# A change to a kernel

A Trainium2 kernel in Tile. Each change is traced through the code before it is run; then its result is given, and at the end why.

## The inputs

From the reference program:

~~~python
D_MODEL = 1024
BATCH = 1
SEQ = 256
DEPTH = 2
N_A_LAYERS = DEPTH // 2
N_B_LAYERS = DEPTH - N_A_LAYERS
LRU_WIDTH = D_MODEL
LRU_HEADS = 8
LRU_BLOCK = LRU_WIDTH // LRU_HEADS
CONV_WIDTH = 4
LRU_C = 8.0
ATTN_HEADS = 16
ATTN_HEAD_DIM = 64
ATTN_WIDTH = ATTN_HEADS * ATTN_HEAD_DIM
Q_BLOCK = 128
PEER_HEADS = 8
PEER_NKEYS = 128
PEER_EXPERTS = PEER_NKEYS * PEER_NKEYS
PEER_TOPK = 16
PEER_QDIM = 256
PEER_HALF = PEER_QDIM // 2
PEER_CHUNK = 128
PLE_DIM = 256
EPS = 1e-6
kernel_name = 'yoco_rglru_stickbreak_peer'
_drawn_inputs = setup_inputs
def setup_inputs(seed: int = 0) -> dict:
    key = jax.random.key(seed)
    ks = jax.random.split(key, 28)
    nrm = jax.random.normal
    f32 = jnp.float32
    a8 = jax.random.uniform(ks[9], (N_A_LAYERS, LRU_WIDTH), f32, 0.9, 0.999)
    a0 = a8 ** (1.0 / LRU_C)
    return {
        'x': nrm(ks[0], (BATCH, SEQ, D_MODEL), f32),
        'p': nrm(ks[1], (DEPTH, BATCH, SEQ, PLE_DIM), f32),
        'norm_mix': 1.0 + 0.02 * nrm(ks[2], (DEPTH, D_MODEL), f32),
        'a_w_in': nrm(ks[3], (N_A_LAYERS, D_MODEL, 2 * LRU_WIDTH), f32) * D_MODEL ** -0.5,
        'a_conv_w': nrm(ks[4], (N_A_LAYERS, CONV_WIDTH, LRU_WIDTH), f32) * CONV_WIDTH ** -0.5,
        'a_conv_b': 0.02 * nrm(ks[5], (N_A_LAYERS, LRU_WIDTH), f32),
        'a_w_r': nrm(ks[6], (N_A_LAYERS, LRU_HEADS, LRU_BLOCK, LRU_BLOCK), f32) * LRU_BLOCK ** -0.5,
        'a_w_i': nrm(ks[7], (N_A_LAYERS, LRU_HEADS, LRU_BLOCK, LRU_BLOCK), f32) * LRU_BLOCK ** -0.5,
        'a_b_r': 0.02 * nrm(ks[8], (N_A_LAYERS, LRU_WIDTH), f32),
        'a_b_i': 0.02 * nrm(ks[10], (N_A_LAYERS, LRU_WIDTH), f32),
        'a_lambda': jnp.log(a0) - jnp.log1p(-a0),
        'a_w_out': nrm(ks[11], (N_A_LAYERS, LRU_WIDTH, D_MODEL), f32) * LRU_WIDTH ** -0.5,
        'kv_norm': 1.0 + 0.02 * nrm(ks[12], (D_MODEL,), f32),
        'w_kv': nrm(ks[13], (D_MODEL, 2 * ATTN_WIDTH), f32) * D_MODEL ** -0.5,
        'b_w_q': nrm(ks[14], (N_B_LAYERS, D_MODEL, ATTN_WIDTH), f32) * D_MODEL ** -0.5,
        'b_w_o': nrm(ks[15], (N_B_LAYERS, ATTN_WIDTH, D_MODEL), f32) * ATTN_WIDTH ** -0.5,
        'norm_ffn': 1.0 + 0.02 * nrm(ks[16], (DEPTH, D_MODEL), f32),
        'peer_w_q': nrm(ks[17], (DEPTH, D_MODEL, PEER_HEADS * PEER_QDIM), f32) * D_MODEL ** -0.5,
        'peer_sub_keys': nrm(ks[18], (DEPTH, PEER_HEADS, 2, PEER_NKEYS, PEER_HALF), f32) * PEER_HALF ** -0.5,
        'peer_u': nrm(ks[19], (DEPTH, PEER_EXPERTS, D_MODEL), f32) * D_MODEL ** -0.5,
        'peer_v': nrm(ks[20], (DEPTH, PEER_EXPERTS, D_MODEL), f32) * (PEER_HEADS * PEER_TOPK) ** -0.5,
        'norm_ple': 1.0 + 0.02 * nrm(ks[21], (DEPTH, D_MODEL), f32),
        'ple_w_gate': nrm(ks[22], (DEPTH, D_MODEL, D_MODEL), f32) * D_MODEL ** -0.5,
        'ple_w_proj': nrm(ks[23], (DEPTH, PLE_DIM, D_MODEL), f32) * PLE_DIM ** -0.5,
        'final_norm': 1.0 + 0.02 * nrm(ks[24], (D_MODEL,), f32),
    }
def setup_inputs(seed=0):
    import zlib
    import numpy as np
    out = dict(_drawn_inputs(seed))
    spreads = {}
    factors = {'norm_mix': 5.044,
     'a_b_r': 8.0,
     'a_b_i': 8.0,
     'kv_norm': 5.493,
     'norm_ffn': 29.029,
     'norm_ple': 200.0,
     'final_norm': 23.282}
    for name, (base, spread) in spreads.items():
        noise = np.random.default_rng([zlib.crc32(name.encode()), seed]).standard_normal(out[name].shape)
        drawn = base * np.exp(spread * noise) if base else spread * noise
        out[name] = __import__('jax').numpy.asarray(drawn.astype(out[name].dtype))
    for name, factor in factors.items():
        out[name] = (out[name] * factor).astype(out[name].dtype)
    return out
~~~

## The kernel

This version passes the check below. Parts that the changes do not touch are left out, as marked.

~~~python
from contextlib import ExitStack
import concourse.bass as bass
import concourse.tile as tile
from concourse import mybir
from concourse._compat import with_exitstack
from concourse.masks import make_identity
F32 = mybir.dt.float32
F32R = mybir.dt.float32r
BF16 = mybir.dt.bfloat16
I32 = mybir.dt.int32
U32 = mybir.dt.uint32
AF = mybir.ActivationFunctionType
ALU = mybir.AluOpType
AX = mybir.AxisListType
PSUM = bass.MemoryType.PSUM
DRAM = bass.MemoryType.DRAM
P = 128
D = 1024
C = D // P
T = 256
DEPTH = 2
NK = 128
K = 16
HEADS = 8
TS = 128
QT = 4
NQ = (T - TS) // QT
PIECES = 16
EPS = 1e-6
LOWEST = -3.0e38
MASKED = -1.0e30
VECS = ["norm_mix0", "norm_mix1", "conv_w0", "conv_w1", "conv_w2", "conv_w3", "conv_b",
        "b_r", "b_i", "lam", "kv_norm", "norm_ffn0", "norm_ffn1", "norm_ple0", "norm_ple1",
        "final_norm"]
class Columns:
    def __init__(self, tiles):
        self.tiles = tiles
    def __getitem__(self, key):
        n = D // len(self.tiles)
        k = key[1].start // n
        return self.tiles[k][:, key[1].start - k * n:key[1].stop - k * n]
class Trunk:
    def __init__(self, ctx, tc, a):
        self.ctx, self.tc, self.nc, self.a = ctx, tc, tc.nc, a
        nc = self.nc
        self.const = ctx.enter_context(tc.tile_pool(name="const", bufs=1))
        self.hid = ctx.enter_context(tc.tile_pool(name="hid", bufs=1))
        self.raws = ctx.enter_context(tc.tile_pool(name="raws", bufs=3))
        self.halves = ctx.enter_context(tc.tile_pool(name="halves", bufs=3))
        self.small = ctx.enter_context(tc.tile_pool(name="small", bufs=1))
        self.dram = ctx.enter_context(tc.tile_pool(name="dram", bufs=1, space=DRAM))
        self.ps_acc = ctx.enter_context(tc.tile_pool(name="ps_acc", bufs=1, space=PSUM))
        self.ps_lin = ctx.enter_context(tc.tile_pool(name="ps_lin", bufs=2, space=PSUM))
        self.ps_misc = ctx.enter_context(tc.tile_pool(name="ps_misc", bufs=2, space=PSUM))
# ... lines 55 to 57 left out
        self.vec = c.tile([P, len(VECS), C], F32, name="vec")
        self.h = self.row_of(self.hid, "h")
        nc.sync.dma_start(self.vec, a["vecs"])
        self.ready = {}
        self.asked, self.cleared = [0] * DEPTH, [0] * DEPTH
        self.head = ExitStack()
        pool = self.head.enter_context(tc.tile_pool(name="head", bufs=1, side="right", reuse_waits="tile"))
        raw = [pool.tile([P, D // 2], F32, name=f"raw{k}") for k in range(2)]
# ... lines 66 to 74 left out
        self.mean = c.tile([P, 1], F32, name="mean")
        nc.vector.memset(self.mean, 1.0 / D)
        self.eps = c.tile([P, 1], F32, name="eps")
        nc.vector.memset(self.eps, EPS)
        self.least = c.tile([P, 1], F32, name="least")
        nc.vector.memset(self.least, 1.3e-35)
        self.ident = c.tile([P, P], F32, name="ident")
        make_identity(nc, self.ident)
        self.iota = c.tile([P, K], BF16, name="iota")
        nc.gpsimd.iota(self.iota, pattern=[[1, K]], base=0, channel_multiplier=0,
                       allow_small_or_imprecise_dtypes=True)
        self.pos = c.tile([P, 2], F32, name="pos")
        nc.gpsimd.iota(self.pos, pattern=[[P, 2]], base=0, channel_multiplier=1,
                       allow_small_or_imprecise_dtypes=True)
        self.ints = c.tile([P, NK], F32, name="ints")
        nc.gpsimd.iota(self.ints, pattern=[[1, NK]], base=0, channel_multiplier=0,
                       allow_small_or_imprecise_dtypes=True)
        self.zero = c.tile([P, 128], F32, name="zero")
        nc.vector.memset(self.zero, 0.0)
        self.G = [self.dram.tile([NK * NK * TS, 1], F32, name=f"G{l}") for l in range(DEPTH)]
    def row_of(self, pool, name):
        return [pool.tile([P, T], F32, name=f"{name}{i}") for i in range(C)]
    def uid(self, s):
        self.n += 1
        return f"{s}_{self.n}"
    def v(self, name, c):
        return self.vec[:, VECS.index(name), c:c + 1]
    def split(self, raw, hi, lo):
        self.copied = self.nc.scalar.copy(out=hi, in_=raw)
        self.lows.append(self.nc.vector.tensor_tensor(out=lo, in0=raw, in1=hi.bitcast(F32), op=ALU.subtract))
        return hi, lo
    def pair(self, pool, shape, tag, bufs=None):
        return [pool.tile(shape, F32R, tag=tag + k, name=self.uid(tag + k), bufs=bufs) for k in "HL"]
    def temp(self):
        return self.small.tile([P, T], F32, tag="temp", name=self.uid("temp"), bufs=2)
    def load(self, dst, src):
        with self.tc.issue_after(self.fetched.ins):
            self.nc.sync.dma_start(dst, src)
    def ahead(self, name, i, pool=None):
        self.ready[name, i] = self.fetch(name, i, pool)
    def fetch(self, name, i, pool=None):
        if (name, i) in self.ready:
            return self.ready.pop((name, i))
        raw = self.raws.tile([P, D], F32, tag="raw", name=self.uid("raw"))
        self.fetched = self.nc.sync.dma_start(raw, self.a[name][i])
        return self.split(raw, *self.pair(pool or self.halves, [P, D], "w"))
    def mm3(self, out, sH, sL, mH, mL, start, stop):
        mm = self.nc.tensor.matmul
        mm(out, lhsT=sH, rhs=mH, start=start, stop=False, skip_group_check=True)
        mm(out, lhsT=sH, rhs=mL, start=False, stop=False, skip_group_check=True)
        mm(out, lhsT=sL, rhs=mH, start=False, stop=stop, skip_group_check=True)
    def lin(self, name, i, xs, ps=None):
        wH, wL = self.fetch(name, i)
        if ps is None:
            ps = self.ps_lin.tile([P, T], F32, tag="lin", name=self.uid("lin"))
        for c in range(C):
            s = slice(c * P, (c + 1) * P)
            self.mm3(ps, wH[:, s], wL[:, s], xs[c][0], xs[c][1], c == 0, c == C - 1)
        return ps
    def lins(self, name, tiles, xs, ps=None, abreast=None):
        ps = ps or (lambda k: self.ps_lin.tile([P, T], F32, tag="lin", name=self.uid("lin")))
        n = abreast or 2
        first = [(self.fetch(name, i), ps(k)) for k, i in enumerate(tiles[:n])]
        for cs in ([c] for c in range(C)) if abreast else (range(C - 1), (C - 1,)):
            for (wH, wL), out in first:
                for c in cs:
                    s = slice(c * P, (c + 1) * P)
                    self.mm3(out, wH[:, s], wL[:, s], xs[c][0], xs[c][1], c == 0, c == C - 1)
        for _, out in first:
            yield out
        for k, i in enumerate(tiles[n:]):
            yield self.lin(name, i, xs, ps(k + n))
    def gain(self, pool, c, g, tag):
        hi, lo = self.pair(pool, [P, T], f"{tag}{c}")
        self.nc.scalar.activation(hi, self.h[c], AF.Copy, scale=self.v(g, c))
        self.lows.append(self.nc.vector.scalar_tensor_tensor(
            out=lo, in0=self.h[c], scalar=self.v(g, c), in1=hi.bitcast(F32), op0=ALU.mult, op1=ALU.subtract))
        return hi, lo
    def tally(self, pool, c, adder, tables=None):
        nc = self.nc
        if c == 0:
            self.tot = pool.tile([P, T], F32, tag="tot", name=self.uid("tot"))
        sq = pool.tile([P, T], F32, tag="sq", name=self.uid("sq"), bufs=2) if c else self.tot
        if c == C - 1:
            with self.tc.issue_after(tables.ins):
                tables = nc.scalar.preload_act_table_set("sqrt_and_others")
            with self.tc.issue_after(tables.ins):
                nc.scalar.activation(sq, self.h[c], AF.Square)
            adder = nc.vector
        else:
            nc.scalar.activation(sq, self.h[c], AF.Square)
        if c:
            adder.tensor_tensor(out=self.tot, in0=self.tot, in1=sq, op=ALU.add)
        if c < C - 1:
            return
        ps = self.ps_misc.tile([P, 512], F32, tag="misc", name=self.uid("ss"))
        for t in range(2):
            nc.tensor.matmul(ps[:, T + t:T + t + 1], lhsT=self.tot[:, t * P:(t + 1) * P], rhs=self.mean,
                             start=True, stop=True)
        r = self.small.tile([P, 2], F32, tag="r", name=self.uid("r"))
        self.sqrt = nc.scalar.activation(r, ps[:, T:T + 2], AF.Sqrt, bias=self.eps)
        nc.vector.reciprocal(r, r)
        for t in range(2):
            nc.tensor.matmul(ps[:, t * P:(t + 1) * P], lhsT=r[:, t:t + 1].to_broadcast([P, P]), rhs=self.ident,
                             start=True, stop=True)
        self.rstd = ps[:, :T], r
    def rstd_sb(self, pool):
        ps, r = self.rstd
        row = pool.tile([P, T], F32, tag="row", name=self.uid("row"))
        self.nc.scalar.copy(out=row, in_=ps)
        return row, r
    def add_h(self, c, ps):
        self.nc.vector.tensor_tensor(out=self.h[c], in0=self.h[c], in1=ps, op=ALU.add)
    def clear_some(self, l):
        self.asked[l] += 1
        if self.asked[l] % 3 and self.cleared[l] < PIECES:
            self.clear(l, self.cleared[l])
            self.cleared[l] += 1
    def clear(self, l, k):
        g = self.G[l].rearrange("(p k r f) one -> k p r (f one)", k=PIECES, p=NK, f=128)
        self.load(g[k], self.zero.unsqueeze(1).to_broadcast([P, NK * TS // PIECES // 128, 128]))
    def rglru(self):
        nc, a, tc = self.nc, self.a, self.tc
        V = nc.vector
        with ExitStack() as ph:
            pool = ph.enter_context(tc.tile_pool(name="lru", bufs=1, reuse_waits="tile"))
            gates = [pool.tile([P, 2, 2, P], F32, name=f"gates{i}") for i in range(C // 2)]
            G = nc.gpsimd
            lam = self.vec[:, VECS.index("lam"), :]
            tiny = lambda s: pool.tile([P, C], F32, name=self.uid(s))
            e, d, s, s2, acc, m = (tiny(k) for k in ("e", "d", "s", "s2", "acc", "m"))
# ... lines 206 to 209 left out
            for c in range(C):
                xs.append(self.gain(pool, c, "norm_mix0", "x"))
                self.tally(pool, c, V, last)
            row, _ = self.rstd_sb(pool)
            G.tensor_scalar(out=d, in0=e, scalar1=2.0, scalar2=None, op0=ALU.add)
            V.reciprocal(d, d)
            G.tensor_tensor(out=s, in0=e, in1=d, op=ALU.mult)
            G.tensor_tensor(out=s2, in0=s, in1=s, op=ALU.mult)
            G.tensor_scalar(out=acc, in0=s2, scalar1=1.0 / 21, scalar2=1.0 / 19, op0=ALU.mult, op1=ALU.add)
            for k in range(17, 0, -2):
                G.tensor_tensor(out=acc, in0=acc, in1=s2, op=ALU.mult)
                G.tensor_scalar(out=acc, in0=acc, scalar1=1.0 / k, scalar2=None, op0=ALU.add)
            G.tensor_tensor(out=acc, in0=acc, in1=s, op=ALU.mult)
            sp8, nsp8 = tiny("sp8"), tiny("nsp8")
            G.tensor_scalar(out=m, in0=m, scalar1=8.0, scalar2=None, op0=ALU.mult)
            G.tensor_scalar(out=acc, in0=acc, scalar1=16.0, scalar2=None, op0=ALU.mult)
            G.tensor_tensor(out=sp8, in0=acc, in1=m, op=ALU.add)
            G.tensor_scalar(out=nsp8, in0=sp8, scalar1=-1.0, scalar2=None, op0=ALU.mult)
            xc, rg, ig, av = (self.row_of(pool, k) for k in ("xc", "rg", "ig", "av"))
            spare = lambda k: self.ps_acc.tile([P, T], F32, tag=f"acc{k % 4}", name=self.uid("x"))
            lins = self.lins("w_in", range(C, 2 * C), xs, spare)
            for c in range(C):
                ps = next(lins)
                if c % 2 == 0:
                    if c + 1 < C:
                        self.ahead("w_in", C + c + 1)
                    self.load(gates[c // 2], a["w_gates"][c // 2])
                self.clear_some(0)
                o = xc[c]
                xb = pool.tile([P, T], F32, tag="xb", name=self.uid("xb"), bufs=2)
                V.tensor_tensor(out=xb, in0=ps, in1=row, op=ALU.mult)
                nc.scalar.activation(o, xb, AF.Identity, scale=self.v("conv_w3", c), bias=self.v("conv_b", c))
                for j in range(1, 4):
                    V.scalar_tensor_tensor(out=o[:, j:], in0=xb[:, :T - j], scalar=self.v(f"conv_w{3 - j}", c),
                                           in1=o[:, j:], op0=ALU.mult, op1=ALU.add)
                g = self.ps_misc.tile([P, 2, T], F32, tag="misc", name=self.uid("gate"))
                nc.tensor.matmul(g[:, 0], lhsT=gates[c // 2][:, c % 2, 0], rhs=o, start=True, stop=True)
                nc.tensor.matmul(g[:, 1], lhsT=gates[c // 2][:, c % 2, 1], rhs=o, start=True, stop=True)
                nc.scalar.activation(rg[c], g[:, 0], AF.Sigmoid, bias=self.v("b_r", c))
                last = nc.scalar.activation(ig[c], g[:, 1], AF.Sigmoid, bias=self.v("b_i", c))
            y = []
            for c in range(C):
                ps = self.lin("w_in", c, xs, self.ps_acc.tile([P, T], F32, tag=f"acc{c % 4}", name=self.uid("y")))
                self.clear_some(0)
                y.append(pool.tile([P, T], F32, name=f"y{c}"))
                V.tensor_tensor(out=y[c], in0=ps, in1=row, op=ALU.mult)
                r = rg[c]
                with tc.issue_after(last.ins):
                    nc.scalar.activation(av[c], r, AF.Exp, scale=nsp8[:, c:c + 1])
                    tanh = nc.scalar.activation(r, r, AF.Tanh, scale=sp8[:, c:c + 1])
                sq = pool.tile([P, T], F32, tag="asq", name=self.uid("asq"), bufs=2)
                G.tensor_tensor(out=sq, in0=av[c], in1=av[c], op=ALU.mult)
                V.scalar_tensor_tensor(out=r, in0=sq, scalar=1.0, in1=r, op0=ALU.add, op1=ALU.mult)
                G.tensor_tensor(out=ig[c], in0=ig[c], in1=xc[c], op=ALU.mult)
            for i in range(3):
                self.ahead("w_out", i, None if i else pool)
            for c in range(C):
                with tc.issue_after(tanh.ins):
                    sqrt = nc.scalar.activation(rg[c], rg[c], AF.Sqrt, bias=self.least)
            gs = []
            for c in range(-4, C):
                if c >= 0:
                    with tc.issue_after(sqrt.ins):
                        nc.scalar.activation(y[c], y[c], AF.Gelu_apprx_tanh)
                    V.tensor_tensor(out=y[c], in0=xc[c], in1=y[c], op=ALU.mult)
# ... lines 275 to 290 left out
    def attention(self):
        nc, a, V, tc = self.nc, self.a, self.nc.vector, self.tc
        with ExitStack() as ph:
            pool = ph.enter_context(tc.tile_pool(name="att", bufs=1, reuse_waits="tile"))
            work = ph.enter_context(tc.tile_pool(name="attw", bufs=2, reuse_waits="tile"))
            ntri = pool.tile([P, P], F32, name="ntri")
            nones = pool.tile([P, P], F32, name="nones")
            valid = pool.tile([P, P], F32, name="valid")
            hide = pool.tile([P, P], BF16, name="hide")
            identb = pool.tile([P, P], BF16, name="identb")
# ... lines 301 to 309 left out
            vv = pool.tile([P, 2, D], F32, name="vv")
# ... lines 311 to 316 left out
            spare = lambda k: self.ps_acc.tile([P, T], F32, tag=f"acc{k % 4}", name=self.uid("k"))
# ... lines 318 to 321 left out
            acc = [self.ps_acc.tile([P, 512], F32, tag=f"acc{i}", name=self.uid("acc")) for i in range(4)]
# ... lines 323 to 333 left out
            for g in range(C):
                ps = self.lin("w_qa", g, xq)
                self.clear_some(1)
                qT = work.tile([P, T], F32, tag="qT", name=self.uid("qT"))
                V.scalar_tensor_tensor(out=qT, in0=ps, scalar=0.125, in1=row, op0=ALU.mult, op1=ALU.mult)
                oT = self.temp()
                for j in range(2):
                    hs = slice(j * 64, (j + 1) * 64)
                    z = self.ps_misc.tile([P, 384], F32, tag="misc", name=self.uid("z"))
# ... lines 343 to 345 left out
                    sp = work.tile([P, 384], F32, tag="sp", name=self.uid("sp"))
# ... lines 347 to 357 left out
                    A = work.tile([P, 384], F32, tag="A", name=self.uid("A"))
                    exp = nc.scalar.activation(A, z, AF.Exp)
                    o = self.ps_acc.tile([P, 512], F32, tag=f"acc{j}", name=self.uid("o"))
# ... lines 361 to 375 left out
    def route(self, l, hd, pool, xs, r):
        nc, a, V = self.nc, self.a, self.nc.vector
        tl = lambda shape, dt, s, bufs=None: pool.tile(shape, dt, tag=s, name=self.uid(s), bufs=bufs)
        keys = tl([P, 2, NK], F32, "keys")
        self.load(keys, a[f"keys{l}"][:, 2 * hd:2 * hd + 2])
        ps_s = self.ps_acc.tile([P, 2, 2, NK], F32, tag=f"acc{hd % 4}", name=self.uid("ps_s"))
        if hd == 0:
            pss = list(self.lins(f"w_q{l}", range(2), xs))
        else:
            spare = lambda p: self.ps_acc.tile([P, T], F32, tag=f"acc{2 + p}", name=self.uid("q")) if hd == 1 else None
            pss = [self.lin(f"w_q{l}", 2 * hd + p, xs, spare(p)) for p in range(2)]
        for p in range(2):
            qT = self.small.tile([P, T], F32, tag="qT", name=self.uid("qT"), bufs=2)
            nc.scalar.copy(out=qT, in_=pss[p])
            for t in range(2):
                nc.tensor.matmul(ps_s[:, t, p], lhsT=qT[:, t * P:(t + 1) * P], rhs=keys[:, p],
                                 start=True, stop=True)
        S = ps_s
        sv, si = tl([P, 2, 2, K], F32, "sv"), tl([P, 2, 2, K], U32, "si")
        for t in range(2):
            for p in range(2):
                yield
                s, s2 = S[:, t, p], tl([P, NK], F32, "s2")
                V.max(out=sv[:, t, p, :8], in_=s)
                V.match_replace(out=s2, in_to_replace=sv[:, t, p, :8], in_values=s, imm_value=LOWEST)
                V.max(out=sv[:, t, p, 8:], in_=s2)
                V.max_index(out=si[:, t, p, :8], in_max=sv[:, t, p, :8], in_values=s)
                V.max_index(out=si[:, t, p, 8:], in_max=sv[:, t, p, 8:], in_values=s2)
        yield
        sif = tl([P, 2, 2, K], BF16, "sif")
        V.tensor_copy(out=sif, in_=si)
        cand, cand2 = tl([P, 2, 80], F32, "cand"), tl([P, 80], F32, "cand2")
        V.tensor_tensor(out=cand[:, :, :16], in0=sv[:, :, 1, :], in1=sv[:, :, 0, 0:1].to_broadcast([P, 2, 16]),
                        op=ALU.add)
        V.tensor_tensor(out=cand[:, :, 16:72].rearrange("p t (a b) -> p t a b", b=8),
                        in0=sv[:, :, 0, 1:8].unsqueeze(3).to_broadcast([P, 2, 7, 8]),
                        in1=sv[:, :, 1, 0:8].unsqueeze(2).to_broadcast([P, 2, 7, 8]), op=ALU.add)
        V.tensor_tensor(out=cand[:, :, 72:80], in0=sv[:, :, 0, 8:16],
                        in1=sv[:, :, 1, 0:1].to_broadcast([P, 2, 8]), op=ALU.add)
        cv, ci = tl([P, 2, K], F32, "cv"), tl([P, 2 * K], U32, "ci")
        for t in range(2):
# ... lines 417 to 422 left out
            if t == 0:
                yield
        yield
        gt, gs = tl([P, 2, K], F32, "gt"), tl([P, 2, 1], F32, "gs")
        V.tensor_tensor(out=gt, in0=cv, in1=cv[:, :, 0:1].to_broadcast([P, 2, K]), op=ALU.subtract)
        if r is not None:
            V.tensor_tensor(out=gt, in0=gt, in1=r.unsqueeze(2).to_broadcast([P, 2, K]), op=ALU.mult)
        nc.scalar.activation(gt, gt, AF.Exp)
        row, col = tl([P, 2 * K], U32, "row"), tl([P, 2 * K], U32, "col")
        V.tensor_scalar(out=row, in0=ci, scalar1=3, scalar2=None, op0=ALU.logical_shift_right)
        V.tensor_scalar(out=col, in0=ci, scalar1=7, scalar2=None, op0=ALU.bitwise_and)
        ab, tail, b8 = tl([P, 2 * K, 2], BF16, "ab"), tl([P, 2 * K], F32, "tail"), tl([P, 2 * K], F32, "b8")
        V.scalar_tensor_tensor(out=tail, in0=row, scalar=9.0, in1=col, op0=ALU.is_equal, op1=ALU.mult)
        V.tensor_scalar(out=b8, in0=row, scalar1=1.0, scalar2=8.0, op0=ALU.is_equal, op1=ALU.mult)
        V.tensor_scalar(out=ab[:, :, 0], in0=row, scalar1=-1.0, scalar2=0.0, op0=ALU.add, op1=ALU.max)
        V.tensor_tensor(out=ab[:, :, 0], in0=ab[:, :, 0], in1=tail, op=ALU.add)
        V.tensor_tensor(out=ab[:, :, 1], in0=col, in1=tail, op=ALU.subtract)
        V.tensor_tensor(out=ab[:, :, 1], in0=ab[:, :, 1], in1=b8, op=ALU.add)
        yield
        hot = tl([P, 4 * K, K], BF16, "hot")
        V.tensor_tensor(out=hot, in0=self.iota.unsqueeze(1).to_broadcast([P, 4 * K, K]),
                        in1=ab.rearrange("p k x -> p (k x)").unsqueeze(2).to_broadcast([P, 4 * K, K]),
                        op=ALU.is_equal)
        yield
        h4 = hot.rearrange("p (t k x) a -> p t k (x a)", t=2, x=2)
        V.tensor_tensor(out=h4, in0=h4,
                        in1=sif.rearrange("p t x a -> p t (x a)").unsqueeze(2).to_broadcast([P, 2, K, 2 * K]),
                        op=ALU.mult)
        yield
        ks = slice(hd * K, (hd + 1) * K)
        V.tensor_reduce(out=self.picks[:, :, ks].rearrange("p t k x -> p t (k x)"),
                        in_=hot.rearrange("p (t m) a -> p t m a", t=2), axis=AX.X, op=ALU.add)
        first, second = self.picks[:, 0, ks, 0], self.picks[:, 0, ks, 1]
        ef, ei = tl([P, K], F32, "ef"), self.places[:, ks]
        V.scalar_tensor_tensor(out=ef, in0=second, scalar=float(NK), in1=first, op0=ALU.mult, op1=ALU.add)
        V.tensor_scalar(out=ei, in0=ef, scalar1=float(TS), scalar2=self.pos[:, 0:1], op0=ALU.mult, op1=ALU.add)
        V.tensor_reduce(out=gs, in_=gt, axis=AX.X, op=ALU.add)
        V.reciprocal(gs, gs)
        V.tensor_tensor(out=self.shares[:, :, ks], in0=gt, in1=gs.to_broadcast([P, 2, K]), op=ALU.mult)
        assert self.cleared[l] == PIECES
        mates = []
        for k in range(hd * K, (hd + 1) * K):
            i = nc.gpsimd.indirect_dma_start(
                out=self.G[l][:, :], out_offset=bass.IndirectOffsetOnAxis(ap=self.places[:, k:k + 1], axis=0),
                in_=self.shares[:, 0, k:k + 1], in_offset=None, compute_op=ALU.add)
            for q in mates:
                self.tc.declare_no_dep(i.ins, q.ins, reason="a head's experts are distinct")
            mates.append(i)
        yield
    def turn_picks(self, pool):
        nc, V = self.nc, self.nc.vector
        ps = self.ps_acc.tile([P, 3, T - TS], F32, tag="acc3", name=self.uid("turn"))
        for i, src in enumerate((self.picks[:, 1, :, 0], self.picks[:, 1, :, 1], self.shares[:, 1])):
            nc.tensor.matmul(ps[:, i], lhsT=src, rhs=self.ident, start=True, stop=True)
        which = pool.tile([P, 2, T - TS], F32, name=self.uid("which"))
        gate = pool.tile([P, 2, T - TS], F32R, name=self.uid("gate"))
        nc.scalar.copy(out=which, in_=ps[:, :2])
        nc.scalar.copy(out=gate[:, 0], in_=ps[:, 2])
        V.tensor_tensor(out=gate[:, 1], in0=ps[:, 2], in1=gate[:, 0].bitcast(F32), op=ALU.subtract)
        self.which, self.gate = which, gate.bitcast(F32)
    def hots(self, pool, q):
        V = self.nc.vector
        ts = slice(q * QT, (q + 1) * QT)
        second = pool.tile([P, QT, NK], F32R, tag="second", name=self.uid("second"), bufs=2)
        V.tensor_tensor(out=second, in0=self.ints.unsqueeze(1).to_broadcast([P, QT, NK]),
                        in1=self.which[:, 1, ts].unsqueeze(2).to_broadcast([P, QT, NK]), op=ALU.is_equal)
        first = pool.tile([P, QT, 2, NK], F32R, tag="first", name=self.uid("first"), bufs=2)
        for j in range(QT):
            t = q * QT + j
            for x in range(2):
                V.tensor_scalar(out=first[:, j, x], in0=self.ints, scalar1=self.which[:, 0, t:t + 1],
                                scalar2=self.gate[:, x, t:t + 1], op0=ALU.is_equal, op1=ALU.mult)
        return second, first
    def bank_of_gates(self, q, hots, A, e):
        nc, V = self.nc, self.nc.vector
        second, first = hots
        ps = self.ps_acc.tile([P, QT, NK], F32, tag=f"acc{q % 4}", name=self.uid("gates"))
        for j in range(QT):
            for x in range(2):
                nc.tensor.matmul(ps[:, j], lhsT=second[:, j], rhs=first[:, j, x], start=j == 0 and x == 0,
                                 stop=x == 1, skip_group_check=True)
        ps = ps.rearrange("p j e -> p e j")
        ts = slice(TS + q * QT, TS + (q + 1) * QT)
        V.tensor_tensor(out=A[:, :e, ts], in0=A[:, :e, ts], in1=ps[:, :e], op=ALU.mult)
        nc.scalar.copy(out=A[:, e:, ts], in_=ps[:, e:])
    def before_peer(self):
        self.early_pool, self.first_pool = ExitStack(), ExitStack()
        self.early, self.first = (st.enter_context(self.tc.tile_pool(name=n, bufs=1, side="right", reuse_waits="tile"))
                                  for st, n in ((self.early_pool, "early"), (self.first_pool, "first")))
        self.x0 = []
    def peer(self, l):
        nc, a, V, tc = self.nc, self.a, self.nc.vector, self.tc
        NB, TAIL, NX = 4, 2, 2
        self.side = side = ExitStack()
        with ExitStack() as ph:
            ph.enter_context(self.early_pool)
            early = self.early
            with ExitStack() as up:
                pool = up.enter_context(tc.tile_pool(name="up", bufs=1, reuse_waits="tile"))
                self.picks = pool.tile([P, 2, HEADS * K, 2], F32, name=self.uid("picks"))
                self.shares = pool.tile([P, 2, HEADS * K], F32, name=self.uid("shares"))
                self.places = pool.tile([P, HEADS * K], I32, name=self.uid("places"))
                stage = up.enter_context(ExitStack())
                rt = stage.enter_context(tc.tile_pool(name="route", bufs=1, reuse_waits="tile"))
                with self.first_pool:
                    row, r = self.rstd
                    heads = [self.route(l, hd, rt, self.x0, r) for hd in range(NX)]
                    next(heads[0])
                    xs = []
                    for c in range(C):
                        x = self.temp()
                        V.scalar_tensor_tensor(out=x, in0=self.h[c], scalar=self.v(f"norm_ffn{l}", c),
                                               in1=row, op0=ALU.mult, op1=ALU.mult)
                        xs.append(self.split(x, *self.pair(pool, [P, T], f"x{c}")))
                    for hd in heads[1:]:
                        next(hd)
                acts = ph.enter_context(tc.tile_pool(name="acts", bufs=1, side="right", reuse_waits="tile"))
                A = acts.tile([P, NK, T], F32, name=self.uid("act"))
                while self.cleared[l] < PIECES:
                    self.clear_some(l)
                heads += [self.route(l, hd, rt, xs, None) for hd in range(NX, HEADS)]
                pieces = (hd for hd in heads for _ in hd)
                made, done, begun = [], 0, None
                for e in range(NK):
                    if begun is None and e >= 4:
                        for _ in range(2):
                            with tc.issue_after(self.lows[-1].ins):
                                if next(pieces, None) is None:
                                    begun = begun or e
                        if begun:
                            stage.close()
                            rt = stage.enter_context(tc.tile_pool(name="hots", bufs=1, reuse_waits="tile"))
                            with tc.issue_after(self.lows[-1].ins):
                                self.turn_picks(rt)
                    bank = self.ps_misc.tile([P, T], F32, tag="misc", name=self.uid("u")) if e % 4 > 1 else None
                    ps = self.lin(f"u{l}", e, xs, bank)
                    if begun:
                        with tc.issue_after(self.lows[-1].ins):
                            for hots in made:
                                self.bank_of_gates(NQ - 1 - done, hots, A, e)
                                done += 1
                            until = min(NQ, NQ * (e - begun + 1) // (NK - 3 - begun))
                            made = [self.hots(rt, NQ - 1 - q) for q in range(done, until)]
                    split = T - QT * done
                    if done:
                        g = rt.tile([P, T - TS], F32, tag="gelu", name=self.uid("gelu"), bufs=2)[:, :QT * done]
                        nc.scalar.activation(g, ps[:, split:], AF.Gelu_apprx_tanh)
                    gelu = nc.scalar.activation(A[:, e, :split], ps[:, :split], AF.Gelu_apprx_tanh)
                    if done:
                        V.tensor_tensor(out=A[:, e, split:], in0=g, in1=A[:, e, split:], op=ALU.mult)
                assert done == NQ
            acc = [self.ps_acc.tile([P, 2, T], F32, tag=f"acc{i}", name=self.uid("acc")) for i in range(4)]
            proj_pool = side.enter_context(tc.tile_pool(name="proj", bufs=1, reuse_waits="tile"))
            late = ph.enter_context(tc.tile_pool(name="late", bufs=3, reuse_waits="tile"))
            def gates(e):
                pool = late if e else early
                gt = pool.tile([P, NB, TS], F32, tag="gt", name=self.uid("gt"))
                self.load(gt, self.G[l].rearrange("(p e t) one -> p e (t one)", p=NK, t=TS)[:, e:e + NB])
                return gt
            ahead, tail = gates(0), []
            for e in range(NK):
                if e % NB == 0:
                    gt, ahead = ahead, gates(e + NB) if e + NB < NK else None
                gp = early if e < 2 else late
                with tc.issue_after(self.lows[-3].ins):
                    V.tensor_tensor(out=A[:, e, :TS], in0=A[:, e, :TS], in1=gt[:, e % NB], op=ALU.mult)
                wH, wL = self.split(A[:, e], *self.pair(gp, [P, T], "a", 2 if e < 2 else None))
                tail.append((e, self.fetch(f"v{l}", e), (wH, wL)))
                if NK - TAIL <= e < NK - 1:
                    continue
                for b in range(4):
                    for k, (vH, vL), (wH, wL) in tail:
                        for c in (2 * b, 2 * b + 1):
                            s = slice(c * P, (c + 1) * P)
                            self.mm3(acc[b][:, c % 2], vH[:, s], vL[:, s], wH, wL,
                                     k == 0 and c % 2 == 0, k == NK - 1)
                tail = []
        self.nextx = side.enter_context(tc.tile_pool(name="nextx", bufs=1, reuse_waits="tile"))
        self.xk, self.ys = [], []
        with ExitStack() as ph:
            pool = ph.enter_context(tc.tile_pool(name="ple", bufs=1, reuse_waits="tile"))
# ... lines 604 to 607 left out
            for c in range(C):
                self.add_h(c, acc[c // 2][:, c % 2])
                xs.append(self.gain(pool, c, f"norm_ple{l}", "x"))
                self.tally(pool, c, nc.gpsimd, gelu)
            row, _ = self.rstd_sb(pool)
            spare = lambda k: self.ps_acc.tile([P, T], F32, tag=f"acc{k % 4}", name=self.uid("gate"))
            lins = self.lins(f"w_gate{l}", range(C), xs, spare)
            gated = []
            helper = lambda c: V if c >= (C - 3 if l == DEPTH - 1 else C - 1) else nc.gpsimd
            for c in range(C + 1):
                if c < C:
                    g = pool.tile([P, T], F32, tag="gate", name=self.uid("gate"), bufs=3)
                    V.tensor_tensor(out=g, in0=next(lins), in1=row, op=ALU.mult)
                    sig = nc.scalar.activation(g, g, AF.Sigmoid)
                    gated.append(g)
                if c:
                    self.add_h(c - 1, gated[c - 1])
# ... lines 625 to 632 left out
    def after_ple(self, l, c):
        if l == 0:
            self.xk.append(self.gain(self.nextx, c, "kv_norm", "xk"))
        else:
            y = self.nextx.tile([P, T], F32, name=f"y{c}")
            self.nc.vector.tensor_scalar(out=y, in0=self.h[c], scalar1=self.v("final_norm", c), scalar2=None,
                                         op0=ALU.mult)
            self.ys.append(y)
    def proj(self, l, pool):
        nc = self.nc
        raw = self.raws.tile([P, D], F32, tag="raw", name=self.uid("praw"))[:, :2 * T]
# ... lines 644 to 647 left out
        for c in range(C):
            ps = self.ps_lin.tile([P, T], F32, tag="lin", name=self.uid("proj"))
# ... lines 650 to 654 left out
    def finish(self):
        r, _ = self.rstd
        with self.tc.tile_pool(name="fin", bufs=1, reuse_waits="tile") as pool:
            for c in range(0, C, 2):
                y = pool.tile([P, 2, T], F32, name=f"y{c}")
                for k in range(2):
                    self.nc.vector.tensor_tensor(out=y[:, k], in0=self.ys[c + k], in1=r, op=ALU.mult)
                self.nc.sync.dma_start(self.a["out"][:, c:c + 2], y)
        self.side.close()
    def run(self):
        self.rglru()
        self.peer(0)
        self.attention()
        self.peer(1)
        self.finish()
@with_exitstack
def trunk(ctx, tc, a):
    Trunk(ctx, tc, a).run()
# ... lines 673 to 675 left out
    def chunks(v):
        return v.reshape(C, P).T
    def tiles(w):
        k, n = w.shape
        t = w.reshape(k // P, P, n // P, P).transpose(2, 1, 0, 3)
        return np.ascontiguousarray(t).reshape(n // P, P, k)
# ... lines 682 to 705 left out
def kernel(**inputs):
# ... lines 707 to 711 left out
    a = {k: nc.dram_tensor(k, v.shape, mybir.dt.from_np(v.dtype), kind="ExternalInput").ap()
         for k, v in arrays.items()}
    a["out"] = nc.dram_tensor("out", (P, C, T), F32, kind="ExternalOutput").ap()
# ... lines 715 to 720 left out
~~~

## The check

Each version is built for the chip and then run in the instruction-level simulator with its race detector on. The run must end, and the outputs must be finite and agree with the reference within bounds. A version can fail by a data race, a semaphore race, a deadlock, NaN or inf, wrong values, a read of memory that it has not written, or a refusal by the build. The simulator fills memory that was never written with NaN and refuses most reads of bytes that still belong to an earlier tile. Tile gives a tile its slot at its first write; tiles of one tag take their slots in the order in which the code first writes them, while other ready work may be reordered; a deadlock over slots is found when the kernel is built.

## Change 1, to the kernel above

~~~diff
--- before.py
+++ after.py
@@ -22,7 +22,10 @@
 NK = 128
 K = 16
 HEADS = 8
-TS = 128
+NG, NJ = 6, 8
+X = NG * NJ
+TS = P + X
+LATE = 3
 QT = 4
 NQ = (T - TS) // QT
 PIECES = 16
@@ -83,8 +86,11 @@
         self.iota = c.tile([P, K], BF16, name="iota")
         nc.gpsimd.iota(self.iota, pattern=[[1, K]], base=0, channel_multiplier=0,
                        allow_small_or_imprecise_dtypes=True)
-        self.pos = c.tile([P, 2], F32, name="pos")
-        nc.gpsimd.iota(self.pos, pattern=[[P, 2]], base=0, channel_multiplier=1,
+        self.pos = c.tile([P, 1], F32, name="pos")
+        nc.gpsimd.iota(self.pos, pattern=[[P, 1]], base=0, channel_multiplier=1,
+                       allow_small_or_imprecise_dtypes=True)
+        self.more = c.tile([P, X], F32, name="more")
+        nc.gpsimd.iota(self.more, pattern=[[1, X]], base=P, channel_multiplier=0,
                        allow_small_or_imprecise_dtypes=True)
         self.ints = c.tile([P, NK], F32, name="ints")
         nc.gpsimd.iota(self.ints, pattern=[[1, NK]], base=0, channel_multiplier=0,
@@ -92,6 +98,8 @@
         self.zero = c.tile([P, 128], F32, name="zero")
         nc.vector.memset(self.zero, 0.0)
         self.G = [self.dram.tile([NK * NK * TS, 1], F32, name=f"G{l}") for l in range(DEPTH)]
+        self.turned = [[self.dram.tile([P, X], dt, name=f"turned{k}{l}") for k, dt in enumerate((I32, F32))]
+                       for l in range(DEPTH)]
     def row_of(self, pool, name):
         return [pool.tile([P, T], F32, name=f"{name}{i}") for i in range(C)]
     def uid(self, s):
@@ -193,6 +201,7 @@
     def clear(self, l, k):
         g = self.G[l].rearrange("(p k r f) one -> k p r (f one)", k=PIECES, p=NK, f=128)
         self.load(g[k], self.zero.unsqueeze(1).to_broadcast([P, NK * TS // PIECES // 128, 128]))
+        assert NK * TS % (PIECES * 128) == 0
     def rglru(self):
         nc, a, tc = self.nc, self.a, self.tc
         V = nc.vector
@@ -455,40 +464,76 @@
         first, second = self.picks[:, 0, ks, 0], self.picks[:, 0, ks, 1]
         ef, ei = tl([P, K], F32, "ef"), self.places[:, ks]
         V.scalar_tensor_tensor(out=ef, in0=second, scalar=float(NK), in1=first, op0=ALU.mult, op1=ALU.add)
-        V.tensor_scalar(out=ei, in0=ef, scalar1=float(TS), scalar2=self.pos[:, 0:1], op0=ALU.mult, op1=ALU.add)
+        V.tensor_scalar(out=ei, in0=ef, scalar1=float(TS), scalar2=self.pos, op0=ALU.mult, op1=ALU.add)
         V.tensor_reduce(out=gs, in_=gt, axis=AX.X, op=ALU.add)
         V.reciprocal(gs, gs)
         V.tensor_tensor(out=self.shares[:, :, ks], in0=gt, in1=gs.to_broadcast([P, 2, K]), op=ALU.mult)
+        if hd < HEADS - LATE:
+            self.scatter(l, hd)
+        yield
+    def scatter(self, l, hd):
         assert self.cleared[l] == PIECES
         mates = []
         for k in range(hd * K, (hd + 1) * K):
-            i = nc.gpsimd.indirect_dma_start(
+            i = self.nc.gpsimd.indirect_dma_start(
                 out=self.G[l][:, :], out_offset=bass.IndirectOffsetOnAxis(ap=self.places[:, k:k + 1], axis=0),
                 in_=self.shares[:, 0, k:k + 1], in_offset=None, compute_op=ALU.add)
             for q in mates:
                 self.tc.declare_no_dep(i.ins, q.ins, reason="a head's experts are distinct")
+            for q, _ in self.mores:
+                self.tc.declare_no_dep(i.ins, q.ins, reason="other positions")
+            for q in self.firsts[-K:]:
+                self.follow(i, q)
             mates.append(i)
-        yield
+        self.firsts += mates
+    def follow(self, i, q):
+        self.tc.add_manual_dep(i.ins, q.ins.name, mybir.DependencyInfo(
+            mybir.DependencyClass.Sync, mybir.DependencyReason.DATA), reason="the same positions")
+    def scatter_more(self, l, hd):
+        for g in range(NG):
+            i = self.nc.gpsimd.indirect_dma_start(
+                out=self.G[l][:, :], out_offset=bass.IndirectOffsetOnAxis(ap=self.place2[:, hd, g:g + 1], axis=0),
+                in_=self.gate2[:, hd, g:g + 1], in_offset=None, compute_op=ALU.add)
+            for q in self.firsts:
+                self.tc.declare_no_dep(i.ins, q.ins, reason="other positions")
+            for q, round in self.mores:
+                if round != g:
+                    self.tc.declare_no_dep(i.ins, q.ins, reason="other positions")
+            if hd:
+                self.follow(i, self.mores[-NG][0])
+            self.mores.append((i, g))
+    def turn_more(self, l, pool, turned):
+        V = self.nc.vector
+        place = pool.tile([P, X], I32, name=self.uid("tplace"))
+        ef, gate = self.which[:, 1, :X], self.gate[:, 0, :X]
+        V.scalar_tensor_tensor(out=ef, in0=self.which[:, 1, :X], scalar=float(NK), in1=self.which[:, 0, :X],
+                               op0=ALU.mult, op1=ALU.add)
+        V.scalar_tensor_tensor(out=place, in0=ef, scalar=float(TS), in1=self.more, op0=ALU.mult, op1=ALU.add)
+        V.tensor_copy(out=gate, in_=turned[:, 2, :X])
+        for src, via, dst in ((place, self.turned[l][0], self.place2), (gate, self.turned[l][1], self.gate2)):
+            self.load(via[:, :], src)
+            self.load(dst, via.rearrange("(h k) (j g) -> (k j) h g", h=HEADS, g=NG))
     def turn_picks(self, pool):
         nc, V = self.nc, self.nc.vector
-        ps = self.ps_acc.tile([P, 3, T - TS], F32, tag="acc3", name=self.uid("turn"))
+        ps = self.ps_acc.tile([P, 3, P], F32, tag="acc3", name=self.uid("turn"))
         for i, src in enumerate((self.picks[:, 1, :, 0], self.picks[:, 1, :, 1], self.shares[:, 1])):
             nc.tensor.matmul(ps[:, i], lhsT=src, rhs=self.ident, start=True, stop=True)
-        which = pool.tile([P, 2, T - TS], F32, name=self.uid("which"))
-        gate = pool.tile([P, 2, T - TS], F32R, name=self.uid("gate"))
+        which = pool.tile([P, 2, P], F32, name=self.uid("which"))
+        gate = pool.tile([P, 2, P], F32R, name=self.uid("gate"))
         nc.scalar.copy(out=which, in_=ps[:, :2])
-        nc.scalar.copy(out=gate[:, 0], in_=ps[:, 2])
-        V.tensor_tensor(out=gate[:, 1], in0=ps[:, 2], in1=gate[:, 0].bitcast(F32), op=ALU.subtract)
+        nc.scalar.copy(out=gate[:, 0, X:], in_=ps[:, 2, X:])
+        V.tensor_tensor(out=gate[:, 1, X:], in0=ps[:, 2, X:], in1=gate[:, 0, X:].bitcast(F32), op=ALU.subtract)
         self.which, self.gate = which, gate.bitcast(F32)
+        return ps
     def hots(self, pool, q):
         V = self.nc.vector
-        ts = slice(q * QT, (q + 1) * QT)
+        ts = slice(X + q * QT, X + (q + 1) * QT)
         second = pool.tile([P, QT, NK], F32R, tag="second", name=self.uid("second"), bufs=2)
         V.tensor_tensor(out=second, in0=self.ints.unsqueeze(1).to_broadcast([P, QT, NK]),
                         in1=self.which[:, 1, ts].unsqueeze(2).to_broadcast([P, QT, NK]), op=ALU.is_equal)
         first = pool.tile([P, QT, 2, NK], F32R, tag="first", name=self.uid("first"), bufs=2)
         for j in range(QT):
-            t = q * QT + j
+            t = X + q * QT + j
             for x in range(2):
                 V.tensor_scalar(out=first[:, j, x], in0=self.ints, scalar1=self.which[:, 0, t:t + 1],
                                 scalar2=self.gate[:, x, t:t + 1], op0=ALU.is_equal, op1=ALU.mult)
@@ -522,6 +567,9 @@
                 self.picks = pool.tile([P, 2, HEADS * K, 2], F32, name=self.uid("picks"))
                 self.shares = pool.tile([P, 2, HEADS * K], F32, name=self.uid("shares"))
                 self.places = pool.tile([P, HEADS * K], I32, name=self.uid("places"))
+                self.place2 = pool.tile([P, HEADS, NG], I32, name=self.uid("place2"))
+                self.gate2 = pool.tile([P, HEADS, NG], F32, name=self.uid("gate2"))
+                self.firsts, self.mores = [], []
                 stage = up.enter_context(ExitStack())
                 rt = stage.enter_context(tc.tile_pool(name="route", bufs=1, reuse_waits="tile"))
                 with self.first_pool:
@@ -553,7 +601,12 @@
                             stage.close()
                             rt = stage.enter_context(tc.tile_pool(name="hots", bufs=1, reuse_waits="tile"))
                             with tc.issue_after(self.lows[-1].ins):
-                                self.turn_picks(rt)
+                                self.turn_more(l, rt, self.turn_picks(rt))
+                            late = list(range(HEADS - LATE, HEADS))
+                            for hd in range(HEADS):
+                                if late:
+                                    self.scatter(l, late.pop(0))
+                                self.scatter_more(l, hd)
                     bank = self.ps_misc.tile([P, T], F32, tag="misc", name=self.uid("u")) if e % 4 > 1 else None
                     ps = self.lin(f"u{l}", e, xs, bank)
                     if begun:
~~~

### Trace

1. Hunks in order.
- Constants: `NG, NJ = 6, 8`, `X = 48`, `TS = 176`, `LATE = 3`; `NQ = 80 // 4 = 20`.
- `pos` shrinks to [P, 1]; new `more` [P, 48] holding 128..175.
- DRAM tiles `turned[l]`, [128, 48] I32 and F32; `G` grows to 128·128·176 rows.
- `clear`: an assert on divisibility.
- `route`: scatter moved to `scatter`, run for heads 0..4; new `follow`, `scatter_more`, `turn_more`; `turn_picks` uses P columns, PSUM tag `acc3`, and writes `gate` only at `X:`; `hots` is offset by X.
- `peer`: `place2`, `gate2` [P, 8, 6] in pool `up`; lists `firsts`, `mores`.
- `peer` loop: `turn_more`, then interleaved late scatters.

The uses of `pos` outside `route`, if any, and the mask setup in `attention` are in left-out lines.

2. `clear`. 128·176 = 22528; 22528 / 2048 = 11, so the assert holds. The rearrange has r = 16384·176 / (16·128·128) = 11, and the broadcast is [P, 22528 // 16 // 128 = 11, 128]. Shapes match. `while self.cleared[l] < PIECES` runs before any generator body reaches `scatter`.

3. Places. `ei = ef*176 + pos`, with pos = partition 0..127. The largest value is 16383·176 + 175 = 2,883,583, below 2^24, so the fp32 arithmetic is exact. In `turn_more`, `place = ef*176 + more` puts position 128 + x at column x. After the transpose, `which[:, :, x]` belongs to token 128 + x, with the pick index h·16 + k on partitions. The reader `"(p e t) one -> p e (t one)", t=TS` gives p = second, e = first, as `ef = second*128 + first` encodes.

4. Round trip through DRAM. `via` is [128, 48], read as `"(h k) (j g) -> (k j) h g"` with h = 8, g = 6, so k = 16 and j = 8. The destination is [128, 8, 6], equal to `place2`. Can `(k j)` merge into one dim? The k step is 48 elements and the j step is 6 with count 8: 6·8 = 48, so it merges to step 6, count 128. The h step is 768, the g step 1. Runs are 24 bytes, 1024 in all, far below the descriptor limit. Dtypes: I32 to I32; `gate` is `self.gate`, bitcast to F32, into F32. No cast on the sync queue. Both loads name the same DRAM tile, so the write and the read are tracked.

5. Uniqueness inside one `scatter_more` DMA. Partition (k, j) carries token 128 + 6j + g and pick k of head hd. Eight distinct tokens times 16 distinct experts of one head give 128 distinct rows. The Trainium skill, DMA: Bandwidth & Descriptors, requires unique indices within one scatter and a semaphore wait between accumulating DMAs on the same bytes; the first part is met.

6. Order among `scatter_more` DMAs. Round g touches tokens with (t − 128) mod 6 = g, so different rounds are disjoint, and tokens ≥ 128 are disjoint from `firsts` (0..127). At hd = 1, g = 0: `mores` has 6 entries, `mores[-6]` is (0, 0). At g = 1: 7 entries, `[-6]` is index 1, (0, 1). At hd = 7, g = 5: 47 entries, `[-6]` is index 41 = (6, 5). Each follows the same round of the previous head with a Sync edge, and the chain covers earlier heads by completion.

7. Order among `scatter` DMAs. Each DMA of head hd follows all of `firsts[-K:]`, the previous head's 16, since `firsts += mates` happens after the loop. Sequence: heads 0..4 in `route`; then scatter 5, more 0, scatter 6, more 1, scatter 7, more 2..7. Head 6 follows head 5 explicitly although `mores` 0 lies between them. Closed by `self.follow(i, q)`.

8. Are the first `scatter_more` DMAs ordered after the clears of `G`? More (0, 0) drops its edges to all of `firsts`. If only the last writer of the bytes were remembered, no direct edge to `clear` would remain. An indirect chain exists: GpSimd issued head 0's scatter only after waiting on the clears' completion, and the `mores` depend on `place2`, which needs all heads' picks. The scheduler could reorder on that queue in principle, but heads 0..4 are ready far earlier. The edge is probable, not printed.

9. The reader `gates(e)` loads `G` after everything. It needs all 16 of head 7's scatters and all six rounds of head 7's `mores`. The passing code had 16 mutually independent last writers, here there are 22 in two groups. No `declare_no_dep` names the reader, so its edges to earlier writers are not dropped by any printed line.

10. Lifetimes. Late scatters read `self.places` and `self.shares`, both in `up`, which outlives `stage.close()`. `scatter` uses nothing from `rt`.

11. In-place use in `turn_more`. `ef` overwrites `which[:, 1, :48]`; `hots` reads columns 48 + q·4 .. with q ≤ 19, so up to 127, untouched. `gate[:, 0, :48]` is written by `tensor_copy` from `turned[:, 2, :48]` before the load reads it. `gate[:, 1, :48]` is never written and never read. The copy reads one PSUM input on VectorE, legal. The first `scalar_tensor_tensor` reads and writes exactly the same elements of `which[:, 1]`. PSUM tile [P, 3, 128] is 1536 bytes, the same as before, since T − TS was 128. ScalarE and VectorE reads of that one tile are serialized by Tile. An F32 write into part of an F32R tile: `gate` feeds only VectorE and a DMA, never a matmul; `first` and `second` are the F32R matmul operands.

12. Gate columns. `bank_of_gates` q writes A at 176 + 4q, from `which` column 48 + 4q, token 128 + 48 + 4q: aligned. With done = 20, `split` = 256 − 80 = 176 = TS. `g` is [P, 80]. `until` reaches 20 at e − begun + 1 = 125 − begun, e = 124, so `done == NQ` at e = 125. The `acc3` slot of `turn` is released after the copy in `turn_more`, whose inputs are all ready; no cycle. The loads in `turn_more` queue on sync behind a weight fetch that precedes them in program order.

13. Space. `gt` grows from 2048 to 2816 bytes per partition: `early` +768, `late` 3 × 768 = +2304. `more` adds 192, `place2` and `gate2` 192 each, `tplace` 192; `gelu` shrinks by 2 × 192 = 384. The `up` phase: const +192, early +768, up +384, hots −192, about +1.1 KiB. The late phase: about +3.2 KiB, with `up` (16 KiB of x pairs) already closed. Known load in the `up` phase: A 131072, h 8192, raws 12288, halves 24576, x pairs 16384, picks, shares and places 3584, hots about 15,000 (second 4096, first 8192, which and gate 2048, gelu 1024), small 4096, early 6144: about 221,700 bytes against 229,376 active per partition. That leaves roughly 7 KiB less the constants, and the scratch carveout size used here is not printed. The sum exceeds 208 KiB, so the passing code must run with a smaller reserve or with pools overlapping by lifetime; the total cannot be closed. The reuse of `which` and `gate` as scratch keeps the growth small.

14. Weighing. No certain fault was found. Possible faults in order met: a refusal for space in the `up` phase (step 13), then a race on `G` reported between scatters or against clear and reader (steps 8, 9). The riskiest new access is the accumulating scatter in `scatter_more`, closed by `self.follow(i, self.mores[-NG][0])` and the disjoint rounds. The forecast is a pass.

Verdict before the run: it passes the check (chance of passing: 60 in 100).

### Result

The version passed the check. It also gave the right result on a Trainium2 chip.

## Why change 1 passed

A near version failed with a data race:

~~~text
RaceCondition: Single-core race (core 0)
READ(G1_142) without proper synchronization with prior op WRITE(G1_142) that updates DMASW5_49 to 544, but this READ only waited on DMASW5_49 >= 528. Both are SDMA packets (numbered per (queue, engine) ring, over the whole run, in the order their producers registered them): prior is packet #269 on SWDGE queue 0 (qPoolDynamic) engine 5; current is packet #276 on SWDGE queue 0 (qPoolDynamic) engine 5: same ring (engine 5), but no packet from #269 up to (not including) #276 carries DMB, and a bit on the later packet itself orders nothing before it. Remedy: DMB on the earlier packet (or one betwee [cut]
[cut]
~~~

From that version to this one:

~~~diff
--- before.py
+++ after.py
@@ -483,6 +483,11 @@
             for q, _ in self.mores:
                 self.tc.declare_no_dep(i.ins, q.ins, reason="other positions")
+            for q in self.firsts[-K:]:
+                self.follow(i, q)
             mates.append(i)
         self.firsts += mates
+    def follow(self, i, q):
+        self.tc.add_manual_dep(i.ins, q.ins.name, mybir.DependencyInfo(
+            mybir.DependencyClass.Sync, mybir.DependencyReason.DATA), reason="the same positions")
     def scatter_more(self, l, hd):
         for g in range(NG):
@@ -496,6 +501,5 @@
                     self.tc.declare_no_dep(i.ins, q.ins, reason="other positions")
             if hd:
-                before = mybir.DependencyInfo(mybir.DependencyClass.Sync, mybir.DependencyReason.DATA)
-                self.tc.add_manual_dep(i.ins, self.mores[-NG][0].ins.name, before, reason="the same positions")
+                self.follow(i, self.mores[-NG][0])
             self.mores.append((i, g))
     def turn_more(self, l, pool, turned):
~~~

The weak point is the accumulating scatter into `self.G[l]`. Two heads can pick the same expert for the same token, so their `compute_op=ALU.add` DMAs hit the same row `ef*TS + pos`. The Trainium skill, DMA: Bandwidth & Descriptors, gives the rule: an accumulating DMA reads its destination and writes it later, and the same queue or engine does not order its read after an earlier DMA's write of those bytes. It must wait for the earlier DMA's semaphore.

Before the change only a head's `mates` were declared independent, so Tile's tracked edge on `G` ordered one head after the previous one. Now six `scatter_more` DMAs sit between heads 5 and 6, and six more between heads 6 and 7, all declared independent of the scatters around them. That likely breaks the tracked head-to-head chain. `for q in self.firsts[-K:]: self.follow(i, q)` restores it with Sync edges to all 16 DMAs of the previous head.

The near version lacks that loop. Its READ of `G1_142` waited for 528 where the WRITE raises 544, one DMA's 16 short. The message does not name the two DMAs. The only edges that the passing version adds run from one head's scatters to the previous head's, so the pair is scatters of two heads. The six packets between #269 and #276 need not be the `NG` DMAs of one `scatter_more`: with one packet per DMA on a ring, layer 0 takes 128 + 48 = 176, heads 0 to 4 of layer 1 take 80 more, and head 5 starts no earlier than #256, so #269 is not its last scatter. Message and skill page agree that sharing a ring does not by itself order a read after an earlier write. The near version on a chip: not run.

The trace in hindsight. Step 7 decided it: it saw `mores` lying between heads 5 and 6 and closed on `self.follow(i, q)`. Step 14 ranked `scatter_more` as riskiest, but the edge to `self.mores[-NG][0]` also stood in the near version that raced; the needed edge was the one in `scatter`.

Steps 8 and 9 rested on a guess about which edges Tile keeps on `G`. Step 13 left the constants out of its sum, and its sum of 221,696 bytes uses the sizes before the change; with its own growth of 1,152 it is 222,848. The build settles the space doubt. The run reported no race between the clears, the scatters and the `gates` loads.

To carry over. When DMAs marked with `declare_no_dep` are interleaved between accumulating scatters that can hit the same rows, check that each such scatter has an explicit Sync edge to every DMA of the previous group that can hit the same rows, or is ordered after its completion in another way. The order that the tracked tile gave before may no longer hold.
